# A change to a kernel

A Trainium2 kernel in raw Bass. Each change is traced through the code before it is run; then its result is given, and at the end why.

## The inputs

From the reference program:

~~~python
D_MODEL = 1024
BATCH = 1
SEQ = 2048
DEPTH = 1
D_MIX = D_MODEL
HEAD_DIM = 64
W_A = D_MIX // 4
W_B = D_MIX // 4
W_C = D_MIX - W_A - W_B
N_HEADS_A = W_A // HEAD_DIM
N_Q_HEADS = W_C // HEAD_DIM
GQA_GROUP = 4
N_KV_HEADS = N_Q_HEADS // GQA_GROUP
KV_W = N_KV_HEADS * HEAD_DIM
CHUNK = 128
CONV_WIDTH = 31
CONV_PAD = CONV_WIDTH // 2
WINDOW = 128
BLOCK = 128
N_BUCKETS = 32
MAX_DISTANCE = 128
LN_EPS = 1e-5
NEG_INF = -1e30
DEEPNORM_ALPHA = (2 * DEPTH) ** 0.25
DEEPNORM_BETA = (8 * DEPTH) ** -0.25
SPLITS = (W_A, W_A, W_A,
          W_B, W_B, W_B,
          W_C, KV_W, KV_W, W_C)
D_IN = 3 * W_A + 3 * W_B + 2 * W_C + 2 * KV_W
ATTN_WIDTH = 3 * D_MODEL // 4
N_ATTN_HEADS = ATTN_WIDTH // HEAD_DIM
CONV_WIDTH_2 = D_MODEL - ATTN_WIDTH
MIX_WIDTH = ATTN_WIDTH + CONV_WIDTH_2
IN_WIDTH = 4 * ATTN_WIDTH + 4 * CONV_WIDTH_2
CONV_K = 3
DILATED_PATTERNS = ((128, 1), (512, 4), (2048, 16))
ROPE_THETA = 10000.0
NORM_EPS = 1e-6
_drawn_inputs = setup_inputs
def setup_inputs(seed=0):
    out = dict(first_inputs(seed))
    for name, value in second_inputs(seed + 1).items():
        if name != "x":
            out[name + "_2"] = value
    return out
def setup_inputs(seed=0):
    import zlib
    import numpy as np
    out = dict(_drawn_inputs(seed))
    spreads = {}
    factors = {'gmlp_ln_g': 7.308,
     'gmlp_ln_b': 8.0,
     'b_spatial': 3.601,
     'conv_b': 8.0,
     'conv_ln_g': 6.17,
     'conv_ln_b': 8.0,
     'attn_sink': 64.0,
     'rel_bias': 3.238,
     'norm_pre_g_2': 3.735,
     'norm_post_g_2': 46.444}
    for name, (base, spread) in spreads.items():
        noise = np.random.default_rng([zlib.crc32(name.encode()), seed]).standard_normal(out[name].shape)
        drawn = base * np.exp(spread * noise) if base else spread * noise
        out[name] = __import__('jax').numpy.asarray(drawn.astype(out[name].dtype))
    for name, factor in factors.items():
        out[name] = (out[name] * factor).astype(out[name].dtype)
    return out
~~~

## The kernel

This version passes the check below. Parts that the changes do not touch are left out, as marked.

~~~python
import itertools
import concourse.bass as bass
from concourse import mybir
F32 = mybir.dt.float32
FR = mybir.dt.float32r
FH = mybir.dt.float16
BF = mybir.dt.bfloat16
ALU = mybir.AluOpType
ACT = mybir.ActivationFunctionType
S, D = 2048, 1024
NT = S // 128
NEG = -1e30
LN_EPS = 1e-5
# ... lines 14 to 19 stand in the diff
class Sem:
    def __init__(self, h):
        self.h, self.n, self.base = h, 0, 0
    def up(self, by=1):
        self.n += by
        return self.h, by
    def at(self, k):
        return self, (self.base + k if k > 0 else 0)
    def now(self):
        return self, self.n
# ... lines 30 to 32 left out
    def wait_ge(self, sem, value):
        if self.seen.get(sem, 0) < value:
            self.seen[sem] = value
            self.e.wait_ge(sem.h, value)
def two_block_program(nc, A, out, ctx, stack):
    pe, act, dve, pool, sp = (Engine(e) for e in (nc.tensor, nc.scalar, nc.vector, nc.gpsimd, nc.sync))
# ... lines 39 to 42 left out
    def sem(name):
        if name not in named:
            kind = kind_of(name)
            old = spare.get(kind)
            named[name] = old.pop() if old else Sem(ctx.enter_context(nc.semaphore(f"{name}_{next(serial)}")))
            named[name].base = named[name].n
        return named[name]
    def sems(name, n):
        return [sem(f"{name}{i}") for i in range(n)]
# ... lines 52 to 66 left out
    def scratch(name, shape, dt=F32):
        return nc.dram_tensor("scr_" + name, shape, dt, kind="Internal").ap()
    def f(ap):
        return ap.bitcast(F32)
    def sb(name, shape, dt=F32, scope=ctx):
        return scope.enter_context(nc.sbuf_tensor(name, shape, dt))
    def sbs(name, n, shape, dt=F32, scope=ctx):
        return [sb(f"{name}{i}", shape, dt, scope) for i in range(n)]
    banks = [ctx.enter_context(nc.psum_tensor(f"bank{i}", [128, 512], F32)) for i in range(8)]
    bank_free = [(sem("p_mm"), 0)] * 8
    class Banks:
        def __init__(self, ids):
            self.ids, self.n = ids, 0
        def take(self, freed):
            b = self.ids[self.n % len(self.ids)]
            self.n += 1
            before, bank_free[b] = bank_free[b], freed
            return banks[b], before
    ident = sb("ident", [128, 128])
    sink = sb("sink", [128, 8])
    gT = sb("gT", [128, 8])
    bT = sb("bT", [128, 8])
    g2T = sb("g2T", [128, 8])
# ... lines 90 to 92 left out
    cw2 = sb("cw2", [128, 2, 3])
# ... lines 94 to 97 left out
    FIRST, REST = (c_first, 48), (c_rest, 128)
    POWER = (g_set, 1)
    def sp_first_constants():
        for dst, src in ((ident[:], A["c_ident"]), (gT[:], A["ln_in_g"].rearrange("(t p) -> p t", p=128)),
                         (bT[:], A["ln_in_b"].rearrange("(t p) -> p t", p=128))):
            nc.sync.dma_start(dst, src, allow_slow_non_contiguous=True).then_inc(*c_first.up(16))
    def sp_other_constants():
        pairs = [(sink[:], A["attn_sink"].partition_broadcast(128).rearrange("p a h -> p (a h)")),
                 (g2T[:], A["norm_pre_g_2"].rearrange("(t p) -> p t", p=128)),
                 (bs[:], A["b_spatial"][0].rearrange("h i -> i h")),
                 (cb[:], A["conv_b"][0].rearrange("(c p) -> p c", p=128))]
# ... lines 109 to 111 left out
        for dst, src in pairs:
# ... lines 113 to 115 left out
        ins = None
# ... lines 117 to 186 left out
    def norm_stage(tag, scope, src, gain, shift, gain_ready, x_ready, late, xh, xl, keep, wts, outs, heads, ones):
# ... lines 188 to 199 left out
        vr = sbs(f"{tag}vr", 2, [128, 512], F32, scope)
# ... lines 201 to 205 left out
        work = [("load", 0)]
# ... lines 207 to 219 left out
        for item in work:
# ... lines 221 to 235 left out
        def sp_fetch(g):
            for t in range(4):
# ... lines 238 to 245 stand in the diff
                dve.wait_ge(*x_in[t].at(16 * (g + 1)))
# ... lines 247 to 413 left out
        d_z, d_cg, d_tap, d_si, d_ug, d_row = sem("d_z"), sem("d_cg"), sem("d_tap"), sem("d_si"), sem("d_ug"), sem("d_row")
        fbuf, tbuf = sbs("s1s", 3, [128, 512], F32, scope), sbs("s1st", 2, [128, 512], F32, scope)
        ain, acc = sb("ain", [128, S + 30], scope=scope), sb("acc", [128, S], scope=scope)
# ... lines 417 to 419 left out
        work, taps, n_bias, n_conv, n_ug = [], [], 0, -1, -1
# ... lines 421 to 444 left out
        for at, item in enumerate(work):
# ... lines 446 to 616 left out
        d_si, d_st, d_nm, d_ws, d_vl, d_sp, d_cb = (sem("d_" + n) for n in ("si", "st", "nm", "ws", "vl", "sp", "cb"))
# ... lines 618 to 624 left out
        rows = {n: sb("row" + n, [128, 256], scope=scope) for n in ("ag", "ab", "cg", "cb")}
        work, open_ = [], [["ws", 0, 0]]
# ... lines 627 to 656 left out
        for at, item in enumerate(work):
# ... lines 658 to 750 left out
                    nc.vector.scalar_tensor_tensor(fbuf[i % 2][:], tbuf[t][:], 1.0, plan["bank", 1, i][0][:], ALU.add, ALU.mult).then_inc(*d_si.up())
# ... lines 752 to 867 left out
        kT = [sb(f"kT{n}", [128, S], FR, scope) for n in ("A", "B", "l")]
# ... lines 869 to 872 left out
        sm, pr = sbs("sm", 3, [128, 384], F32, scope), sbs("pr", 5, [128, 384], F32, scope)
        pth, ptl = sbs("pth", 4, [128, 384], FH, scope), sbs("ptl", 4, [128, 384], FH, scope)
        mx = sbs("mx", 3, [128, 5, 8], F32, scope)
        wo = OutWeights("wo", scope, A["w_out"][0], 128, 1, wo_hi, wo_lo)
        q_in, g_in, k_in, b_in, v_in = sems("q", 2), sems("cg", 3), sems("k1", 4), sems("b1", 4), sems("v1", 4)
        p_s, p_pt, p_o = sem("p_s"), sem("p_pt"), sem("p_o")
        a_ph, a_ex, a_sk = sem("a_ph"), sem("a_ex"), sem("a_sk")
        d_mx, d_pl, d_nm, d_y, d_ns = sem("d_mx"), sem("d_pl"), sem("d_nm"), sem("d_y"), sem("d_ns")
        g_y, g_w = sem("g_y"), sem("g_w")
        wo.split_by(g_w, 2)
        N = 8 * NT
        units = []
        sbk, tbk, obk = Banks([0, 1, 2, 3]), Banks([4, 5]), Banks([6, 7])
# ... lines 886 to 1052 left out
    def project_stage(scope, Y, wo):
# ... lines 1054 to 1057 left out
        xr = sbs("xr", 5, [128, D], F32, scope)
        st, mv, rs = sb("stP", [128, 5, 12], scope=scope), sb("mvP", [128, 5, 2], scope=scope), sb("rsP", [128, 5], scope=scope)
        y_in, x_in, x_out, c_in, x_last = sems("yin", 3), sems("xr", 5), sems("xo", 5), sem("ld0"), sem("x1last")
        p_tr, p_mm = sem("p_tr"), sem("p_mm")
        a_yh = sem("a_yh")
        d_yl, d_rs, d_z, d_st, d_fn = sem("d_yl"), sem("d_rs"), sem("d_z"), sem("d_st"), sem("d_fn")
        g_bc, g_rs, g_pw, g_fn = sem("g_bc"), sem("g_rs"), sem("g_pw"), sem("g_fn")
        tbk, mbk = Banks([0, 1, 2, 3]), Banks([4, 5, 6, 7])
        t_bank, m_bank = {}, {}
        for n in range(NT):
# ... lines 1068 to 1073 stand in the diff
                pe.wait_ge(*before)
                pe.wait_ge(*y_in[n % 3].at(16 * (n // 3 + 1)))
                for c in range(4):
                    src = yin[n % 3][:, 128 * c:128 * c + 128] if h == 0 else Y[:, n, 128 * c:128 * c + 128]
                    ins = nc.tensor.transpose(bank[:, 128 * c:128 * c + 128], src, ident[:])
                ins.then_inc(*p_tr.up())
        def pe_program():
            pe_turn(0)
            for n in range(NT):
# ... lines 1083 to 1086 left out
                for h in range(2):
# ... lines 1088 to 1091 left out
                    products(bank[:], lambda c: (yh[:, c, :], yl[:, c, :]), lambda c: (wo.hi[:, c, cs], wo.lo[:, c, cs]), 8).then_inc(*p_mm.up())
        def act_program():
            for n in range(NT):
                for h in range(2):
                    act.wait_ge(*p_tr.at(2 * n + h + 1))
# ... lines 1097 to 1103 stand in the diff
        def dve_turn(n):
# ... lines 1105 to 1170 left out
        def sp_program():
# ... lines 1172 to 1175 left out
            sp_fetch(2)
# ... lines 1177 to 1183 stand in the diff
        pool_program()
# ... lines 1185 to 1191 stand in the diff
        p_mm, a_q, a_qh, d_rp, d_ql = sem("p_mm"), sem("a_q"), sem("a_qh"), sem("d_rp"), sem("d_ql")
        hbuf, lbuf = sbs("s2sh", 2, [128, 512], FR, scope), sbs("s2sl", 2, [128, 512], FR, scope)
        cosT, sinT = sb("cosT", [128, S], scope=scope), sb("sinT", [128, S], scope=scope)
        qf, qr = sbs("qf", 3, [128, 512], F32, scope), sbs("qr", 2, [128, 512], F32, scope)
        bk, tiles = Banks(range(8)), []
        for n in range(6):
            dst, r0, scale = ((q2h, q2l), 256 * n, -0.125) if n < 3 else ((k2h, k2l), 256 * (n - 3), 1.0)
# ... lines 1199 to 1203 left out
        N = len(tiles)
# ... lines 1205 to 1220 left out
        def act_split(m):
            act.wait_ge(*d_rp.at(3 * m + 3))
            act.wait_ge(*h_out[m % 2].at(16 * (m // 2)))
            act.wait_ge(*d_ql.at(m - 1))
            nc.scalar.activation(hbuf[m % 2][:], qf[m % 3][:], ACT.Copy).then_inc(*a_qh.up())
# ... lines 1226 to 1242 stand in the diff
        def sp_store(m):
            x = tiles[m]
            dh, dl = (d[x["r"]:x["r"] + 128, x["c"]:x["c"] + 512] for d in x["dst"])
            sp.wait_ge(*a_qh.at(m + 1))
            nc.sync.dma_start(dh, f(hbuf[m % 2][:])).then_inc(*h_out[m % 2].up(16))
# ... lines 1248 to 1268 left out
    def gate_stage(scope, wts, first, xh, xl):
        begin()
        s_out, h_out, l_out = sems("sf", 3), sems("sh", 2), sems("sl", 2)
        p_mm = sem("p_mm")
        a_hc, a_t, a_bh = sem("a_hc"), sem("a_t"), sem("a_bh")
# ... lines 1274 to 1280 stand in the diff
        for n, (what, c) in enumerate(kinds):
# ... lines 1282 to 1295 left out
        def pe_program():
            for x in tiles:
# ... lines 1298 to 1300 left out
                pe_dense(x["kind"], x["step"], x["g"], first + x["n"], wts, xh, xl, bank).then_inc(*p_mm.up())
        def act_program():
# ... lines 1303 to 1312 stand in the diff
                    nc.scalar.activation(tbuf[x["t"]][:], bank[:], ACT.Tanh, scale=0.5).then_inc(*a_t.up())
                    if what == "bt":
# ... lines 1315 to 1317 left out
                        nc.scalar.activation(hbuf[(k - 1) % 2][:], tbuf[x["t"]][:], ACT.Copy).then_inc(*a_bh.up())
        def dve_program():
            for x in tiles:
                bank, what, k, c = x["bank"][0], x["what"], x["k"], x["c"]
# ... lines 1322 to 1341 stand in the diff
                    nc.vector.tensor_tensor(acc[:, s:s + 512], bank[:], acc[:, s:s + 512], ALU.mult).then_inc(*d_bg.up())
                elif what == "bt":
                    tb, hb, lb = tbuf[x["t"]], hbuf[(k - 1) % 2], lbuf[(k - 1) % 2]
                    dve.wait_ge(*a_t.at(x["tk"]))
                    nc.vector.scalar_tensor_tensor(tb[:], tb[:], 1.0, bank[:], ALU.add, ALU.mult).then_inc(*d_bs.up())
# ... lines 1347 to 1378 left out
        pe_program()
# ... lines 1380 to 1402 stand in the diff
            nb = NT // d
            for g in range(16):
# ... lines 1405 to 1410 stand in the diff
            t = len(mixes)
            mixes.append(dict(j=j, q=quarter, final=final, by=by, t=t))
            mixing.append([t, [None] * delay + ["A"] + [None] * (3 if j < 5 else 0) + list("BCDEFG")])
        def mix_on(most, list_):
            for entry in mixing[:most]:
                part_ = entry[1].pop(0)
                if part_:
                    list_.append(("mix", entry[0], part_))
                if part_ == "G":
                    mixed[mixes[entry[0]]["j"], mixes[entry[0]]["q"]] = entry[0]
                if not entry[1]:
                    mixing.remove(entry)
        pair_parts, loading = [], []
        work += [("pair", 0, 4, k) for k in range(10)] + [("values", 0)] + [("pair", 0, 4, k) for k in range(10, 40)]
        def step(s):
# ... lines 1426 to 1431 left out
            if 0 <= s - 4 < N:
                work.append(("rest", s - 4))
            if 0 <= s - 6 < N:
# ... lines 1435 to 1457 stand in the diff
        def fetch_on(s_):
            while (5, s_ // 4) not in mixed:
                mix_on(2, later)
# ... lines 1461 to 1464 left out
        for n in range(NT):
# ... lines 1466 to 1469 left out
            if n + 2 < NT:
                fetch_on(n + 2)
            later.append(("project", n))
            mix_on(2, later)
# ... lines 1474 to 1479 stand in the diff
        OPS = {"B": 3, "D": 5, "F": 4, "G": 6}
        for item in work + later:
# ... lines 1482 to 1491 stand in the diff
                x = units[item[1]]
                if x["g"] % 2 == 0:
                    on_act = x["d"] < 16 and x["g"] % 4 == 2
                    n_row[not on_act] += 1
                    o_bank = obk.take(a_row.at(n_row[0]) if on_act else d_row.at(n_row[1]))
# ... lines 1497 to 1503 stand in the diff
                if part_ == "A":
                    m["slot"], m["k"] = len(mix_order) % 2, len(mix_order)
# ... lines 1506 to 1509 left out
                if part_ in OPS:
                    mix_n[m["by"]] += OPS[part_]
                    after[item[1], part_] = (g_mix if m["by"] == "pool" else d_mix).at(mix_n[m["by"]])
                if part_ == "G":
# ... lines 1514 to 1530 stand in the diff
            src = [kept[m["j"] % 2][:, 4 * m["q"]:4 * m["q"] + 4, :], c[:, :, 0, :], c[:, :, 1, :]]
            heads = [x[:, :, 0:130].rearrange("p t (h c) -> p t h c", h=2) for x in src]
            return src, heads, ce[k][:, 3], [ce[k][:, n] for n in range(3)], cd[k]
        def mix_ops(eng, e, m, part_, done):
# ... lines 1535 to 1554 left out
            elif part_ == "G":
# ... lines 1556 to 1562 left out
                e.tensor_tensor(V[0], V[0], V[2], ALU.add).then_inc(*done.up())
                gv = gt[m["slot"]][:].rearrange("p t (h c) -> p t h c", h=2)
                eng.wait_ge(*done.now())
                eng.wait_ge(*g_in[m["slot"]].at(16 * (m["k"] // 2 + 1)))
                e.tensor_tensor(gv, V[0], gv, ALU.mult).then_inc(*done.up())
        def mix_dst(m):
            return y2[512 * m["q"]:512 * m["q"] + 512, 128 * m["j"]:128 * m["j"] + 128].rearrange("(t p) c -> p t c", p=128)
        def pe_unit(item):
            if item[0] == "scores":
                u, x = item[1], units[item[1]]
# ... lines 1573 to 1590 stand in the diff
                w, p = x["w"], pr[u % 4]
                bank, before = x["t"]
                pe.wait_ge(*before)
                pe.wait_ge(*a_ex.at(2 * u + 2))
                for hh in range(2):
                    for c in range(x["nk"]):
                        ins = nc.tensor.transpose(bank[:, w * hh + 128 * c:w * hh + 128 * c + 128], p[:, hh, 128 * c:128 * c + 128], ident[:])
# ... lines 1598 to 1617 left out
        def act_unit(item):
# ... lines 1619 to 1636 left out
            elif item[0] == "mix" and item[2] == "C":
                m = mixes[item[1]]
                act.wait_ge(*after[item[1], "B"])
                nc.scalar.activation(ce[m["slot"]][:, 0:3], ce[m["slot"]][:, 0:3], ACT.Exp).then_inc(*a_mix.up())
        def dve_unit(item):
            if item[0] == "scores":
                u, x = item[1], units[item[1]]
                w, row = x["w"], row_of(x)
# ... lines 1645 to 1653 stand in the diff
                w = 2 * x["w"]
                dve.wait_ge(*a_ph.at(u + 1))
                nc.vector.scalar_tensor_tensor(ptl[u % 3][:, 0:w], x["t"][0][:, 0:w], PSCALE, pth[u % 3][:, 0:w], ALU.mult, ALU.subtract).then_inc(*d_pl.up())
# ... lines 1657 to 1662 left out
            elif item[0] == "mix":
                m, part_ = mixes[item[1]], item[2]
                src, _, M, _, _ = mix_views(m)
                if part_ == "B":
# ... lines 1667 to 1673 left out
                    dve.wait_ge(*d_min.now())
                    nc.vector.tensor_tensor(M, M, src[2][:, :, 130:132], ALU.min).then_inc(*d_min.up())
                elif part_ == "E":
                    dve.wait_ge(*after[item[1], "D"])
                    nc.vector.reciprocal(M, M).then_inc(*d_rec.up())
# ... lines 1679 to 1685 stand in the diff
                    if item[2] == "G":
                        pool.wait_ge(*after[item[1], "G"])
                        nc.gpsimd.dma_start(mix_dst(m), gt[m["slot"]][:]).then_inc(*yp[m["slot"]].up(16))
        def sp_unit(item):
            if item[0] == "pair":
                _, j, parts, k = item
                c, hh, part_ = k // 10, k % 10 // 5, k % 5
                cols = slice(S // parts * c, S // parts * c + S // parts)
                done = q0_in[c] if parts > 1 else qk_in[j % 2]
                rows, own, buf = slice(128 * j + 64 * hh, 128 * j + 64 * hh + 64), slice(64 * hh, 64 * hh + 64), qk[j % 2]
                half = slice(64 * (part_ // 2), 64 * (part_ // 2) + 64)
# ... lines 1697 to 1703 stand in the diff
                    nc.sync.dma_start(f(buf[2 + hh][half, cols]), k2h[rows, cols]).then_inc(*done.up(16))
# ... lines 1705 to 1742 stand in the diff
            elif item[0] == "mix" and item[2] == "G" and mixes[item[1]]["by"] == "dve":
# ... lines 1744 to 1755 stand in the diff
        wait_all(hand_over([g_mix, *yp, *cm_in, *g_in]))
        scope.__exit__(None, None, None)
        with stack() as sc:
# ... lines 1759 to 1762 left out
            xr, ybuf = sbs("x2r", 3, [128, D], F32, sc), sbs("yo", 3, [128, D], F32, sc)
# ... lines 1764 to 1852 left out
            def sp_out(item):
                if item[0] == "fetch":
# ... lines 1855 to 1861 left out
                    for dst, src in zip(yt[n % 3], (c2h, c2l)):
                        nc.sync.dma_start(f(dst[:, 6:8, :]), src[:, rows].rearrange("(c p) s -> p c s", p=128)).then_inc(*t_in[n % 3].up(16))
                    sp.wait_ge(*g_y2.at(n - 2))
                    nc.sync.dma_start(xr[n % 3][:], x1[rows, :]).then_inc(*x_in[n % 3].up(16))
                elif item[0] == "split" and item[1] + 2 < wp.n:
                    wp.sp_load(item[1] + 2)
# ... lines 1868 to 1874 stand in the diff
                sp_out(item)
# ... lines 1876 to 1895 left out
    x1 = scratch("x1", [S, D])
    toep, biasd = scratch("toep", [8, 512]), scratch("biasd", [128, 8, 384])
    q2h, q2l = scratch("q2h", [768, S]), scratch("q2l", [768, S])
    k2h, k2l = scratch("k2h", [768, S]), scratch("k2l", [768, S])
# ... lines 1900 to 1906 stand in the diff
    AU, AV, AG, BA, BB, BG, CQ, CK, CV, CG = 0, 256, 512, 768, 1024, 1280, 1536, 2048, 2176, 2304
# ... lines 1908 to 1918 left out
    def queries(p0):
        def dst(i):
            r, c = 128 * (p0 + i // 4), 512 * (i % 4)
            return qh[r:r + 128, c:c + 512], ql[r:r + 128, c:c + 512]
        return dst
    with stack() as sc:
# ... lines 1925 to 1931 stand in the diff
            wait_all(hand_over())
        with stack() as s2:
            spatial_stage(s2, wts, 9, xh, xl)
            wait_all(hand_over())
    with stack() as s1:
        Y = sb("Y", [128, NT, 512], scope=s1)
        wo_hi, wo_lo = (sb("wo" + n, [128, 8, D], FR, s1) for n in "hl")
        with stack() as sc:
# ... lines 1940 to 1946 stand in the diff
    chunks2 += [chunk("f", [(H2, 128), (C2, 128)]), chunk("f", [(B2, 128), (GC2, 128)]), chunk("n", [(G2, 256)]),
                chunk("f", [(H2 + 128, 128), (C2 + 128, 128)]), chunk("f", [(B2 + 128, 128), (GC2 + 128, 128)]),
                chunk("n", [(G2 + 256, 256)]), chunk("n", [(G2 + 512, 256)])]
    def values(c):
        return lambda i: v23[256 * i:256 * i + 256, 4 * VW * c:4 * VW * c + 4 * VW].rearrange("(u p) c -> p u c", p=128)
    with stack() as sc:
# ... lines 1953 to 1959 stand in the diff
            wait_all(hand_over())
        with stack() as s2:
# ... lines 1962 to 2002 left out
~~~

## The check

Each version is built for the chip and then run in the instruction-level simulator with its race detector on. The run must end, and the outputs must be finite and agree with the reference within bounds. A version can fail by a data race, a semaphore race, a deadlock, NaN or inf, wrong values, a read of memory that it has not written, or a refusal by the build. The simulator fills memory that was never written with NaN and refuses most reads of bytes that still belong to an earlier tile.

## Change 1, to the kernel above

~~~diff
--- before.py
+++ after.py
@@ -14,6 +14,7 @@
 RMS_EPS = 1e-6
 DEEPNORM = 2 ** 0.25
 PATTERNS = (1, 4, 16)
+STRIPES = {1: 16, 4: 4, 16: 1}
 PSCALE = 1024.0
 VW = 194
 PW = 132
@@ -238,8 +239,9 @@
                 r = (4 * g + t) * 128
                 if g > 0:
                     sp.wait_ge(*p_tr.at(8 * g))
-                elif x_ready is not None:
-                    sp.wait_ge(*x_ready[t])
+                elif t == 0:
+                    for token in x_ready:
+                        sp.wait_ge(*token)
                 nc.sync.dma_start(xs[t][:], src[r:r + 128, :]).then_inc(*x_in[t].up(16))
         def dve_scale(g):
             for t in range(4):
@@ -1068,6 +1070,8 @@
             for h in range(2):
                 t_bank[n, h] = tbk.take(d_yl.at(2 * n + h + 1))
                 m_bank[n, h] = mbk.take(d_z.at(2 * n + h + 1))
+        def x1_rows(n):
+            return x1.rearrange("(r t l) c -> t l r c", r=16, t=NT)[n]
         def pe_turn(n):
             for h in range(2):
                 bank, before = t_bank[n, h]
@@ -1097,7 +1101,7 @@
                     act.wait_ge(*p_mm.at(2 * (n - 2)))
                     nc.scalar.activation(yt[n % 3][0][:, 4 * h:4 * h + 4, :], t_bank[n, h][0][:].rearrange("p (k s) -> p k s", k=4), ACT.Copy).then_inc(*a_yh.up())
             act.wait_ge(*d_fn.at(NT + 2))
-            nc.scalar.dma_start(x1[128 * (NT - 1):S, :], xr[(NT - 1) % 5][:]).then_inc(*x_last.up(16))
+            nc.scalar.dma_start(x1_rows(NT - 1), xr[(NT - 1) % 5][:]).then_inc(*x_last.up(16))
         def dve_residual(n):
             dve.wait_ge(*x_in[n % 5].at(16 * (n // 5 + 1)))
             nc.vector.tensor_scalar(xr[n % 5][:], xr[n % 5][:], mu_in[:, n:n + 1], rs_in[:, n:n + 1], ALU.subtract, ALU.mult).then_inc(*d_rs.up())
@@ -1177,7 +1181,7 @@
             for n in range(NT):
                 if n > 0:
                     sp.wait_ge(*g_fn.at(2 * n))
-                    nc.sync.dma_start(x1[128 * (n - 1):128 * n, :], xr[(n - 1) % 5][:]).then_inc(*x_out[(n - 1) % 5].up(16))
+                    nc.sync.dma_start(x1_rows(n - 1), xr[(n - 1) % 5][:]).then_inc(*x_out[(n - 1) % 5].up(16))
                 if n + 3 < NT:
                     sp_fetch(n + 3)
         sp_program()
@@ -1185,7 +1189,7 @@
         dve_program()
         act_program()
         pe_program()
-        return [(x_out[t], x_out[t].base + 16) for t in range(4)]
+        return [s.now() for s in (*x_out, x_last)]
     def rope_stage(scope, wts, first, xh, xl):
         begin()
         h_out, l_out, r_in, c_in = sems("sh", 2), sems("sl", 2), sems("qr", 2), sem("ld0")
@@ -1226,17 +1230,18 @@
         def dve_program():
             for m in range(N):
                 x = tiles[m]
-                c, q, r = x["c"], qf[m % 3], qr[m % 2]
+                q, r = (b[:].rearrange("p (r l) -> p r l", r=4) for b in (qf[m % 3], qr[m % 2]))
+                cos, sin = (b[:].rearrange("p (l r) -> p r l", r=16)[:, 4 * x["g"]:4 * x["g"] + 4, :] for b in (cosT, sinT))
                 dve.wait_ge(*a_q.at(m + 1))
                 dve.wait_ge(*r_in[m % 2].at(64 * (m // 2 + 1)))
                 dve.wait_ge(*c_in.at(32))
-                nc.vector.tensor_tensor(q[:], q[:], cosT[:, c:c + 512], ALU.mult).then_inc(*d_rp.up())
-                nc.vector.tensor_tensor(r[:], r[:], sinT[:, c:c + 512], ALU.mult).then_inc(*d_rp.up())
+                nc.vector.tensor_tensor(q, q, cos, ALU.mult).then_inc(*d_rp.up())
+                nc.vector.tensor_tensor(r, r, sin, ALU.mult).then_inc(*d_rp.up())
                 dve.wait_ge(*d_rp.now())
-                nc.vector.tensor_tensor(q[:], q[:], r[:], ALU.add).then_inc(*d_rp.up())
+                nc.vector.tensor_tensor(q, q, r, ALU.add).then_inc(*d_rp.up())
                 dve.wait_ge(*a_qh.at(m + 1))
                 dve.wait_ge(*l_out[m % 2].at(16 * (m // 2)))
-                nc.vector.scalar_tensor_tensor(lbuf[m % 2][:], q[:], 1.0, f(hbuf[m % 2][:]), ALU.mult, ALU.subtract).then_inc(*d_ql.up())
+                nc.vector.scalar_tensor_tensor(lbuf[m % 2][:], qf[m % 3][:], 1.0, f(hbuf[m % 2][:]), ALU.mult, ALU.subtract).then_inc(*d_ql.up())
         def pool_program():
             for n in range(6):
                 wts.pool_split(first + n + 1)
@@ -1274,7 +1279,8 @@
         d_z, d_hc, d_cv, d_bg, d_bs, d_bl, d_si = (sem("d_" + n) for n in ("z", "hc", "cv", "bg", "bs", "bl", "si"))
         fbuf, tbuf = sbs("s3s", 3, [128, 512], F32, scope), sbs("s3st", 2, [128, 512], F32, scope)
         hbuf, lbuf = sbs("s3sh", 2, [128, 512], FR, scope), sbs("s3sl", 2, [128, 512], FR, scope)
-        uin, acc = sb("uin", [128, S + 2], scope=scope), sb("acc2", [128, S], scope=scope)
+        uin, acc = sb("uin", [128, 18, 128], scope=scope), sb("acc2", [128, S], scope=scope)
+        taps = uin[:].rearrange("p r l -> p (r l)")
         kinds = (("hc", 0), ("bg", 0), ("gate", 0), ("hc", 1), ("bg", 1), ("gate", 1), ("gate", 2))
         bk, tiles, t_n, t_free = Banks(range(8)), [], 0, [(p_mm, 0)] * 2
         count = dict.fromkeys(("ha", "hd", "ba", "bt", "gate"), 0)
@@ -1303,10 +1309,10 @@
             for x in tiles:
                 bank, what, k = x["bank"][0], x["what"], x["k"]
                 if what == "ha":
-                    s = 2 + 512 * (x["i"] % 4)
+                    i4 = 4 * (x["i"] % 4)
                     act.wait_ge(*p_mm.at(x["mm"]))
                     act.wait_ge(*d_cv.at(3 * x["c"]))
-                    nc.scalar.activation(uin[:, s:s + 512], bank[:], ACT.Copy).then_inc(*a_hc.up())
+                    nc.scalar.activation(uin[:, 2 + i4:6 + i4, :], bank[:].rearrange("p (r l) -> p r l", r=4), ACT.Copy).then_inc(*a_hc.up())
                 elif what in ("bt", "gate"):
                     act.wait_ge(*p_mm.at(x["mm"]))
                     act.wait_ge(*x["t_before"])
@@ -1322,20 +1328,24 @@
                 s = 512 * (x["i"] % 4)
                 if what == "ha" and x["i"] == 0:
                     dve.wait_ge(*d_cv.at(3 * c))
-                    nc.vector.memset(uin[:, 0:2], 0.0).then_inc(*d_z.up())
+                    nc.vector.memset(uin[:, 0:2, 0:1], 0.0).then_inc(*d_z.up())
                 elif what == "hd":
                     dve.wait_ge(*p_mm.at(x["mm"]))
                     dve.wait_ge(*a_hc.at(k))
-                    nc.vector.tensor_tensor(uin[:, 2 + s:514 + s], bank[:], uin[:, 2 + s:514 + s], ALU.mult).then_inc(*d_hc.up())
+                    i4 = 4 * (x["i"] % 4)
+                    own = uin[:, 2 + i4:6 + i4, :]
+                    nc.vector.tensor_tensor(own, bank[:].rearrange("p (r l) -> p r l", r=4), own, ALU.mult).then_inc(*d_hc.up())
                     if x["i"] == 7:
                         dve.wait_ge(*d_hc.now())
                         dve.wait_ge(*d_z.now())
+                        nc.vector.tensor_copy(uin[:, 0:2, 1:128], uin[:, 16:18, 0:127]).then_inc(*d_z.up())
+                        dve.wait_ge(*d_z.now())
                         dve.wait_ge(*REST)
                         dve.wait_ge(*d_bl.at(4 * c))
-                        nc.vector.tensor_scalar(acc[:], uin[:, 0:S], cw2[:, c, 0:1], None, ALU.mult).then_inc(*d_cv.up())
+                        nc.vector.tensor_scalar(acc[:], taps[:, 0:S], cw2[:, c, 0:1], None, ALU.mult).then_inc(*d_cv.up())
                         for m in range(1, 3):
                             dve.wait_ge(*d_cv.now())
-                            nc.vector.scalar_tensor_tensor(acc[:], uin[:, m:m + S], cw2[:, c, m:m + 1], acc[:], ALU.mult, ALU.add).then_inc(*d_cv.up())
+                            nc.vector.scalar_tensor_tensor(acc[:], taps[:, 128 * m:128 * m + S], cw2[:, c, m:m + 1], acc[:], ALU.mult, ALU.add).then_inc(*d_cv.up())
                 elif what == "ba":
                     dve.wait_ge(*p_mm.at(x["mm"]))
                     dve.wait_ge(*d_cv.at(3 * c + 3))
@@ -1380,23 +1390,25 @@
     def dilated_stage(late_scope, out_dst):
         begin()
         kept = sbs("kept", 2, [128, NT, PW], F32, late_scope)
+        part_rows = sbs("prow", 2, [128, NT, PW], F32, late_scope)
         cm, gt = sbs("cm", 2, [128, 4, 2, PW], F32, late_scope), sbs("gt", 2, [128, 4, 128], F32, late_scope)
         ce, cd = sbs("ce", 2, [128, 4, 4, 2], F32, late_scope), sbs("cd", 2, [128, 4, 4, 2], F32, late_scope)
         wp = OutWeights("wp", late_scope, A["w_out_2"], 256, 2, None, None)
         scope = stack().__enter__()
-        qk = [[sb(f"qk{n}{i}", [128, S], FR, scope) for n in ("qA", "qB", "kA", "kB", "lA", "lB")] for i in range(2)]
+        qk = [[sb(f"qk{n}{i}", [128, S], FR, scope) for n in ("qA", "qB", "kA", "kB", "l")] for i in range(2)]
+        qd = [sbs(f"qd{i}", 2, [128, 4, 128], FR, scope) for i in range(3)]
         vr = sbs("v2", 2, [128, 16, 2 * VW], BF, scope)
-        ob = sbs("ob", 4, [128, 4, PW], F32, scope)
         sm, pr = sbs("s2m", 3, [128, 2, 256], F32, scope), sbs("p2r", 4, [128, 2, 256], F32, scope)
         pth, ptl = sbs("p2h", 3, [128, 512], FH, scope), sbs("p2l", 3, [128, 512], FH, scope)
-        mask2 = sb("mask2", [128, 256], scope=scope)
-        m_in, qk_in, q0_in, v_in, o_out = sem("ld0"), sems("qk", 2), sems("qk0", 4), sems("v2", 2), sems("ob", 4)
+        mask = {d: sb(f"mask{d}", [128, 256], scope=scope) for d in PATTERNS}
+        m_in, qk_in, q0_in, v_in, o_out = sem("ld0"), sems("qk", 2), sems("qk0", 4), sems("v2", 2), sems("ob", 2)
         cm_in, g_in, yp, yo = sems("cm", 2), sems("gt", 2), sems("yp", 2), sems("yo", 2)
         p_s, p_pt, p_o = sem("p_s"), sem("p_pt"), sem("p_o")
         a_ph, a_ex, a_row, a_mix = sem("a_ph"), sem("a_ex"), sem("a_row"), sem("a_mix")
-        d_mx, d_pl, d_row, d_min, d_rec, d_mix = (sem("d_" + n) for n in ("mx", "pl", "row", "min", "rec", "mix"))
-        g_zero, g_mix = sem("g_zero"), sem("g_mix")
-        pairs = [(j, d) for j in range(6) for d in (PATTERNS if j < 5 else PATTERNS[::-1])]
+        d_mx, d_pl, d_row, d_min, d_rec, d_mix, d_mask = (sem("d_" + n) for n in ("mx", "pl", "row", "min", "rec", "mix", "mask"))
+        g_q, g_mix = sem("g_q"), sem("g_mix")
+        ORDER = PATTERNS[::-1]
+        pairs = [(j, d) for j in range(6) for d in (ORDER if j < 5 else ORDER[::-1])]
         N = 16 * len(pairs)
         units = []
         for n, (j, d) in enumerate(pairs):
@@ -1405,6 +1417,10 @@
                 r, b = g // nb, g % nb
                 nk = 2 if b else 1
                 units.append(dict(n=n, j=j, d=d, g=g, r=r, b=b, nk=nk, w=128 * nk, v0=r * nb + b - nk + 1))
+        fours = [u for u in range(0, N, 4) if units[u]["d"] < 16]
+        for n, u in enumerate(fours):
+            for x in units[u:u + 4]:
+                x["of4"] = n
         work, later, mixing, n_mix = [], [], [], 0
         mixes, mixed = [], {}
         def mix(j, quarter, final, delay, by, list_):
@@ -1435,23 +1451,25 @@
                 work.append(("gather", s - 6))
                 x = units[s - 6]
                 j, d, g = x["j"], x["d"], x["g"]
-                if g == 15 and d == 16 and j < 5:
+                if g == 15 and d == 1 and j < 5:
                     for quarter in range(4):
                         mix(j, quarter, quarter == 3, 9 * quarter, "pool", work)
-                if j == 5 and d == 1 and g % 4 == 3:
+                if j == 5 and d == 16 and g % 4 == 3:
                     mix(j, g // 4, False, 0, "pool" if g == 3 else "dve", work)
         for s in range(N):
             n, g = s // 16, s % 16
             j, d = pairs[n]
             step(s)
-            mix_on(2 if (j, d) == (5, 1) else 4, work)
+            mix_on(2 if (j, d) == (5, 16) else 4, work)
             if g == 6 and n + 1 < len(pairs):
                 work.append(("values", n + 1))
-            if g == 7 and d == 1:
+            if s % 2 == 0 and s - s % 4 + 8 in fours:
+                work.append(("reorder", s - s % 4 + 8, s % 4 // 2))
+            if g == 7 and d == 16:
                 loading = [("pair", j + 1, 1, k) for k in range(10)] if j + 1 < 6 else []
             if (j, d, g) == (5, 4, 0):
                 work += [("weights", 0), ("weights", 1)]
-            if (g + 16 * PATTERNS.index(d) if d < 16 else 0) >= 8 and g % 2 == 0 and loading:
+            if (g + 16 * ORDER.index(d) if d > 1 else 0) >= 8 and g % 2 == 0 and loading:
                 work.append(loading.pop(0))
         for s in range(N, N + 6):
             step(s)
@@ -1474,6 +1492,7 @@
             mix_on(2, later)
         later.append(("finish", NT - 1))
         sbk, tbk, obk = Banks([0, 1, 2, 3]), Banks([4, 5]), Banks([6, 7])
+        ob_n, ob_free, parts_at = [0, 0], [], {}
         n_ob, n_row, row_at, o_bank, values_at, v_n = 0, [0, 0], {}, None, {}, [0, 0]
         after, mix_n, stored, y_n = {}, {"pool": 0, "dve": 0}, {}, {"pool": [0, 0], "dve": [0, 0]}
         mix_order, min_n, act_n = {}, 0, 0
@@ -1482,10 +1501,13 @@
             if item[0] == "scores":
                 x = units[item[1]]
                 x["s"] = sbk.take(d_mx.at(2 * item[1] + 2))
-                if x["d"] > 1:
-                    if x["g"] % 4 == 0:
-                        n_ob += 1
+                if x["d"] < 16:
+                    n_ob += x["g"] == 0
                     x["ob"] = n_ob - 1
+                    if x["g"] == 0:
+                        ob_free.append(o_out[x["ob"] % 2].at(ob_n[x["ob"] % 2]))
+                        ob_n[x["ob"] % 2] += 16 * STRIPES[x["d"]]
+                        parts_at.setdefault(x["j"], []).append(o_out[x["ob"] % 2].at(ob_n[x["ob"] % 2]))
             elif item[0] == "turn":
                 units[item[1]]["t"] = tbk.take(d_pl.at(item[1] + 1))
             elif item[0] == "gather":
@@ -1497,7 +1519,7 @@
                 x["o"], x["row_by"], x["rows"] = o_bank, on_act, (a_row.at(n_row[0]), d_row.at(n_row[1]))
             elif item[0] == "values":
                 n = item[1]
-                v_n[n % 2] += 16 * (4 if pairs[n][1] == 4 else 1)
+                v_n[n % 2] += 16 * STRIPES[pairs[n][1]]
                 values_at[n] = v_in[n % 2].at(v_n[n % 2])
             elif item[0] == "mix":
                 m, part_ = mixes[item[1]], item[2]
@@ -1514,17 +1536,22 @@
                     y_n[m["by"]][m["slot"]] += 16
                     stored[item[1]] = (yp if m["by"] == "pool" else yo)[m["slot"]].at(y_n[m["by"]][m["slot"]])
         mix_of = {(m["j"], m["q"]): m["t"] for m in mixes}
+        def blocks(x, d):
+            return x.rearrange("p (r t l) -> p t r l", t=NT, l=8 * d)
+        def stripes(x, d):
+            return x.rearrange("(r t l) c -> r l t c", t=NT, l=8 * d)
         def before_row(x):
-            if x["d"] == 1:
+            if x["d"] == 16:
                 return after[mix_of[x["j"] - 2, 3], "G"] if x["j"] >= 2 else d_mx.at(0)
-            return o_out[x["ob"] % 4].at(16 * (x["ob"] // 4))
+            return ob_free[x["ob"]]
+        def out_of(x):
+            return kept[x["j"] % 2] if x["d"] == 16 else part_rows[x["ob"] % 2]
         def row_of(x):
-            return kept[x["j"] % 2][:, x["g"], :] if x["d"] == 1 else ob[x["ob"] % 4][:, x["g"] % 4, :]
+            return out_of(x)[:, x["g"], :]
         def rows_of(x):
-            g = x["g"]
-            return kept[x["j"] % 2][:, g - 1:g + 1, 0:130] if x["d"] == 1 else ob[x["ob"] % 4][:, g % 4 - 1:g % 4 + 1, 0:130]
+            return out_of(x)[:, x["g"] - 1:x["g"] + 1, 0:130]
         def own_rows(m):
-            n = next(n for n, p in enumerate(pairs) if p == (m["j"], 1))
+            n = next(n for n, p in enumerate(pairs) if p == (m["j"], 16))
             return 16 * n + (15 if m["j"] < 5 else 4 * m["q"] + 3)
         def mix_views(m):
             c, k = cm[m["slot"]], m["slot"]
@@ -1573,18 +1600,20 @@
                 j, d, w, buf = x["j"], x["d"], x["w"], qk[x["j"] % 2]
                 bank, before = x["s"]
                 if j == 0:
-                    for c in range(x["g"] // 4 + 1 if d == 1 else 4):
+                    for c in range(x["g"] // 4 + 1 if d == 16 else 4):
                         pe.wait_ge(*q0_in[c].at(160))
                 else:
                     pe.wait_ge(*qk_in[j % 2].at(160 * ((j + 1) // 2)))
-                pe.wait_ge(*g_zero.at(4))
+                if d < 16:
+                    pe.wait_ge(*g_q.at(2 * (x["of4"] + 1)))
                 pe.wait_ge(*before)
-                q0, k0 = x["r"] + d * 128 * x["b"], x["r"] + d * 128 * (x["b"] - x["nk"] + 1)
-                qc, kc = slice(q0, q0 + d * 127 + 1, d), slice(k0, k0 + d * (w - 1) + 1, d)
+                g, k0 = x["g"], x["g"] - x["nk"] + 1
                 for hh in range(2):
-                    dst = bank[:, 256 * hh:256 * hh + w]
-                    nc.tensor.matmul(dst, buf[hh][:, qc], buf[2 + hh][:, kc], start=True, stop=False)
-                    ins = nc.tensor.matmul(dst, buf[hh][:, qc], buf[4 + hh][:, kc], start=False, stop=True)
+                    dst = bank[:, 256 * hh:256 * hh + w].rearrange("p (t r l) -> p t r l", t=x["nk"], l=8 * d)
+                    q = buf[hh][:, 128 * g:128 * g + 128] if d == 16 else qd[x["of4"] % 3][hh][:, g % 4, :]
+                    own = slice(64 * hh, 64 * hh + 64)
+                    nc.tensor.matmul(dst, q, blocks(buf[2 + hh][:], d)[:, k0:g + 1], start=True, stop=False)
+                    ins = nc.tensor.matmul(dst, q[own], blocks(buf[4][:], d)[own, k0:g + 1], start=False, stop=True)
                 ins.then_inc(*p_s.up())
             elif item[0] == "turn":
                 u, x = item[1], units[item[1]]
@@ -1645,9 +1674,9 @@
                 dve.wait_ge(*p_s.at(u + 1))
                 dve.wait_ge(*a_ex.at(2 * (u - 2)))
                 dve.wait_ge(*before_row(x))
-                dve.wait_ge(*m_in.at(16))
+                dve.wait_ge(*d_mask.at(2))
                 for hh in range(2):
-                    nc.vector.tensor_tensor_reduce(sm[u % 3][:, hh, 0:w], x["s"][0][:, 256 * hh:256 * hh + w], mask2[:, 256 - w:256], 1.0, -NEG,
+                    nc.vector.tensor_tensor_reduce(sm[u % 3][:, hh, 0:w], x["s"][0][:, 256 * hh:256 * hh + w], mask[x["d"]][:, 256 - w:256], 1.0, -NEG,
                                                    ALU.add, ALU.min, row[:, 130 + hh:131 + hh]).then_inc(*d_mx.up())
             elif item[0] == "rest":
                 u, x = item[1], units[item[1]]
@@ -1679,7 +1708,16 @@
                 if m["by"] == "dve" and part_ in OPS:
                     mix_ops(dve, nc.vector, m, part_, d_mix)
         def pool_unit(item):
-            if item[0] == "mix":
+            if item[0] == "reorder":
+                _, u, hh = item
+                x = units[u]
+                j, d, g, n = x["j"], x["d"], x["g"], x["of4"]
+                if n >= 3:
+                    pool.wait_ge(*p_s.at(fours[n - 3] + 4))
+                for token in [q.at(160) for q in q0_in] if j == 0 else [qk_in[j % 2].at(160 * ((j + 1) // 2))]:
+                    pool.wait_ge(*token)
+                nc.gpsimd.tensor_copy(qd[n % 3][hh][:].rearrange("p t (r l) -> p t r l", l=8 * d), blocks(qk[j % 2][hh][:], d)[:, g:g + 4]).then_inc(*g_q.up())
+            elif item[0] == "mix":
                 m = mixes[item[1]]
                 if m["by"] == "pool" and item[2] in OPS:
                     mix_ops(pool, nc.gpsimd, m, item[2], g_mix)
@@ -1697,7 +1735,7 @@
                 if j >= 2:
                     sp.wait_ge(*p_s.at(48 * (j - 1)))
                 if part_ == 4:
-                    nc.sync.dma_start(f(buf[4 + hh][own, cols]), k2l[rows, cols]).then_inc(*done.up(16))
+                    nc.sync.dma_start(f(buf[4][own, cols]), k2l[rows, cols]).then_inc(*done.up(16))
                 elif part_ % 2 == 0:
                     nc.sync.dma_start(f(buf[hh][half, cols]), (q2h, q2l)[hh ^ (part_ // 2)][rows, cols]).then_inc(*done.up(16))
                 else:
@@ -1705,38 +1743,32 @@
             elif item[0] == "values":
                 n = item[1]
                 j, d = pairs[n]
-                nb, c = NT // d, 2 * VW * j
+                c = 2 * VW * j
                 if n >= 2:
                     sp.wait_ge(*p_o.at(16 * (n - 1)))
-                if d == 16:
-                    nc.sync.dma_start(vr[n % 2][:], v23.rearrange("(p r) c -> p r c", r=16)[:, :, c:c + 2 * VW]).then_inc(*v_in[n % 2].up(16))
-                else:
-                    view = v23.rearrange("(b p r) c -> r p b c", p=128, r=d)
-                    for r in range(d):
-                        nc.sync.dma_start(vr[n % 2][:, r * nb:r * nb + nb, :], view[r][:, :, c:c + 2 * VW]).then_inc(*v_in[n % 2].up(16))
+                for r in range(STRIPES[d]):
+                    nc.sync.dma_start(vr[n % 2][8 * d * r:8 * d * r + 8 * d, :, :], stripes(v23[:, c:c + 2 * VW], d)[r]).then_inc(*v_in[n % 2].up(16))
             elif item[0] == "weights":
                 wp.sp_load(item[1])
             elif item[0] == "gather":
                 u, x = item[1], units[item[1]]
                 j, d, g = x["j"], x["d"], x["g"]
-                if g % 4 == 3 and d > 1:
-                    p = part[PATTERNS.index(d) - 1][j]
-                    dst = (p.rearrange("(b p r) c -> r p b c", p=128, r=4)[g // 4] if d == 4 else
-                           p.rearrange("(p r) c -> p r c", r=16)[:, g - 3:g + 1, :])
+                if g == 15 and d < 16:
                     for token in x["rows"]:
                         sp.wait_ge(*token)
                     sp.wait_ge(*d_mx.at(2 * u + 2))
-                    nc.sync.dma_start(dst, ob[x["ob"] % 4][:]).then_inc(*o_out[x["ob"] % 4].up(16))
+                    for r in range(STRIPES[d]):
+                        nc.sync.dma_start(stripes(part[d][j], d)[r], out_of(x)[8 * d * r:8 * d * r + 8 * d, :, :]).then_inc(*o_out[x["ob"] % 2].up(16))
             elif item[0] == "mix" and item[2] == "A":
                 m = mixes[item[1]]
                 j, q, k, slot = m["j"], m["q"], m["k"], m["slot"]
                 rows = slice(512 * q, 512 * q + 512)
-                for i in range(4):
-                    sp.wait_ge(*o_out[i].at(16 * (2 * j + 2)))
+                for token in parts_at[j]:
+                    sp.wait_ge(*token)
                 if k >= 2:
                     sp.wait_ge(*after[mix_order[k - 2], "G"])
-                for n in range(2):
-                    nc.sync.dma_start(cm[slot][:, :, n, :], part[n][j][rows, :].rearrange("(t p) c -> p t c", p=128)).then_inc(*cm_in[slot].up(16))
+                for n, d in enumerate((4, 1)):
+                    nc.sync.dma_start(cm[slot][:, :, n, :], part[d][j][rows, :].rearrange("(t p) c -> p t c", p=128)).then_inc(*cm_in[slot].up(16))
                 if k >= 2:
                     sp.wait_ge(*stored[mix_order[k - 2]])
                 nc.sync.dma_start(gt[slot][:], sg2[rows, 128 * j:128 * j + 128].rearrange("(t p) c -> p t c", p=128)).then_inc(*g_in[slot].up(16))
@@ -1744,12 +1776,14 @@
                 m = mixes[item[1]]
                 sp.wait_ge(*after[item[1], "G"])
                 nc.sync.dma_start(mix_dst(m), gt[m["slot"]][:]).then_inc(*yo[m["slot"]].up(16))
-        def pool_zeros():
-            for buf in qk:
-                for hh in range(2):
-                    nc.gpsimd.memset(f(buf[4 + hh][64 - 64 * hh:128 - 64 * hh, :]), 0.0).then_inc(*g_zero.up())
-        nc.sync.dma_start(mask2[:], A["c_mask2"]).then_inc(*m_in.up(16))
-        pool_zeros()
+        nc.sync.dma_start(mask[16][:], A["c_mask2"]).then_inc(*m_in.up(16))
+        for d in (4, 1):
+            for r in range(STRIPES[d]):
+                nc.sync.dma_start(sm[d // 4][8 * d * r:8 * d * r + 8 * d, 0, :], A["c_mask2"].rearrange("(l r) k -> r l k", r=STRIPES[d])[r]).then_inc(*m_in.up(16))
+        dve.wait_ge(*m_in.at(16 * 21))
+        for d in (4, 1):
+            nc.vector.tensor_copy(mask[d][:].rearrange("p (t r l) -> p t r l", t=2, l=8 * d),
+                                  sm[d // 4][:, 0, :].rearrange("p (t l r) -> p t r l", t=2, l=8 * d)).then_inc(*d_mask.up())
         for program in (sp_unit, pool_unit, dve_unit, act_unit, pe_unit):
             for item in work:
                 program(item)
@@ -1868,7 +1902,7 @@
                 elif item[0] == "finish":
                     n = item[1]
                     sp.wait_ge(*g_y2.at(n + 1))
-                    nc.sync.dma_start(out_dst[128 * n:128 * n + 128, :], ybuf[n % 3][:]).then_inc(*o2_out[n % 3].up(16))
+                    nc.sync.dma_start(out_dst.rearrange("(l r) c -> r l c", r=16)[n], ybuf[n % 3][:]).then_inc(*o2_out[n % 3].up(16))
             nc.sync.dma_start(pg[:], A["norm_post_g_2"].partition_broadcast(128)).then_inc(*pg_in.up(16))
             for item in later:
                 sp_unit(item)
@@ -1900,7 +1934,7 @@
     v23 = scratch("v23", [S, 12 * VW], BF)
     sg2 = scratch("sg2", [S, 768])
     c2h, c2l = scratch("c2h", [256, S]), scratch("c2l", [256, S])
-    part = [[scratch(f"part{i}_{j}", [S, PW]) for j in range(6)] for i in range(2)]
+    part = {d: [scratch(f"part{d}_{j}", [S, PW]) for j in range(6)] for d in (4, 1)}
     y2 = scratch("y2", [S, 768])
     def chunk(kind, cols, fast=False, scale=1.0):
         return dict(kind=kind, cols=cols, fast=fast, scale=scale)
@@ -1925,7 +1959,7 @@
         xh, xl = sb("xh", [128, 8, S], FR, sc), sb("xl", [128, 8, S], FR, sc)
         wts = Weights("w1", sc, A["w_in"][0], chunks1)
         with stack() as s2:
-            norm_stage("a", s2, x, gT, bT, FIRST, None, False, xh, xl, True, wts, (keys_or_values, queries(0), queries(2)), (4, 2), False)
+            norm_stage("a", s2, x, gT, bT, FIRST, (), False, xh, xl, True, wts, (keys_or_values, queries(0), queries(2)), (4, 2), False)
             wait_all(hand_over())
         with stack() as s2:
             conv_stage(s2, wts, 3, xh, xl)
@@ -1940,7 +1974,7 @@
             wo = window_stage(sc, Y, wo_hi, wo_lo)
             wait_all(hand_over())
         with stack() as sc:
-            x1_first = project_stage(sc, Y, wo)
+            x1_done = project_stage(sc, Y, wo)
     Q2, K2, V2, G2, H2, B2, C2, GC2 = 0, 768, 1536, 2304, 3072, 3328, 3584, 3840
     chunks2 = [chunk("n", [(V2 + 256 * c, 256)], True) for c in range(3)]
     chunks2 += [chunk("f", [(at + 256 * c, 256)]) for at in (Q2, K2) for c in range(3)]
@@ -1953,7 +1987,7 @@
         xh, xl = sb("xh2", [128, 8, S], FR, sc), sb("xl2", [128, 8, S], FR, sc)
         wts = Weights("w2", sc, A["w_in_2"], chunks2)
         with stack() as s2:
-            norm_stage("b", s2, x1, g2T, None, REST, x1_first, True, xh, xl, False, wts, [values(c) for c in range(3)], (2, 4), True)
+            norm_stage("b", s2, x1, g2T, None, REST, x1_done, True, xh, xl, False, wts, [values(c) for c in range(3)], (2, 4), True)
             wait_all(hand_over())
         with stack() as s2:
             rope_stage(s2, wts, 3, xh, xl)
~~~

### Trace

1. The hunks, in order.
- `STRIPES = {1: 16, 4: 4, 16: 1}` is added.
- `norm_stage`: all `x_ready` tokens are waited once, at g=0, t=0.
- `project_stage`: x1 is stored through `x1_rows`, and every `x_out` plus `x_last` is returned.
- Rope: `cosT`/`sinT` are read with stride 16.
- Gate: `uin` becomes [128,18,128], a wrap copy is added, and taps step by 128.
- Dilated stage: `part_rows`, `qd`, three masks and one `l` buffer; `ob` and the zero memsets go; pair order is reversed; `reorder` items run on Pool; value and partial DMAs go by stripe; `o_out` shrinks to 2 semaphores.
- Output: stored rows are permuted back. `part` becomes a dict.

2. x1 layout. `"(r t l) c -> t l r c"` has r=16, t=16, l=8. Partition p=16l+r of block n goes to row 128r+8n+l. Token s therefore lands at 128(s%16)+s//16. Token 0 goes to 0, token 17 to 129, token 2047 to 2047, so the map is one to one. The destination is [8,16,1024] against a [128,1024] source. Element count and order agree: l is outer, r inner. The SBUF side keeps partitions in dim 0, as the Trainium skill's DMA page requires. Whether the builder insists on equal ranks is not printed.

3. Does the next stage read x1 before all of it lands? Block 0 now needs rows from all 16 stores. `[s.now() for s in (*x_out, x_last)]` is taken after all programs are issued, so it holds final counts. SP waits on all six before its first x1 load, and later loads follow on the same queue. The first norm passes `()`, over which the loop is empty. Ordered.

4. Rope. Columns 512g.. hold r=4g..4g+3 and l=0..127. The cosine view `"p (l r) -> p r l"` sliced at `4*x["g"]` yields column 16l+r, the token itself. Tile key `g` is set in left-out lines. `lbuf` reads flat `qf` after `a_qh`, which followed `d_rp`. Correct.

5. Convolution. Row r+2 of `uin` holds residue r, and tap m reads row r+m, token 16l+r+m-2. For r=0, m=0, l=5 that is token 78 = 16·4+14, kept in row 16, column 4. The copy `uin[:, 0:2, 1:128] <- uin[:, 16:18, 0:127]` puts it at row 0, column 5. Column 0 is zeroed by the memset. Is the copy early? It stands after waits on `d_hc.now()` and `d_z.now()`, and a new `d_z.now()` guards the taps. For c=1 the memset and the Act writes wait for `d_cv` at 3. The last tap reads 256..2303, exactly 18·128. Closed.

6. Block geometry. `blocks(x, d)` uses l=8d. For d=4, g=4r+b, token r+4i+512b sits at 512(i%4)+128r+32b+i//4, which is stripe i%4, t=g, l=i//4. For d=1 it is 128(i%16)+8b+i//16, again t=g. For d=16 it is 128g+i. Scores use `k0:g+1`, and `v0` = g-nk+1 agrees. Value stripes put (r,l) on partition 8d·r+l, matching the transposed probability order.

7. Masks. Query partition 8d·r+l must take source row l·R+r; `"(l r) k -> r l k"` gives that, and the key side `"p (t l r) -> p t r l"` does the same per half. DMAs number 1+4+16=21, the waited 16·21. DVE scores wait `d_mask.at(2)`, so staging in `sm[0]` and `sm[1]` is read before overwriting. Act reads `sm` only later.

8. Score products. For hh=0 `buf[0]` has q-high on 0..63 and q-low on 64..127; for hh=1 the halves swap. `q[own]` is thus q-high in both cases. `buf[4]` has k-low of each head in its own half, written by `part_ == 4`. K=64 at start 0 or 64 is legal. Dropping the other half drops only products with zeros. Does hh=1's start spoil hh=0? The PSUM page says only bits are cleared, and hh=0's pair is complete. No unwritten bytes are read despite the removed memsets.

9. Reorder. The first group is u=16: s=8 emits hh 0, s=10 emits hh 1. The next, u=20, comes at s=12,14. PE waits `g_q.at(2*(of4+1))`: 2, then 4. For n=3 (u=28) Pool waits `p_s.at(20)`, all four units of group 0; at s=20 units 0..19 already precede it in order. The three `qd` slots are safe. Last trip: j=5 begins with d=1 at u=240, reordered at s=232,234. Is qk[1] loaded? Loads come at d=16 g=8,10,12,14 and d=4 g=0..10, ten in all, so yes. Reloading qk waits `p_s.at(48*(j-1))`; PE had waited `g_q` before those units, so Pool's reads are covered.

10. Partial rows. `n_ob` rises at g=0 of each d<16 pair: (0,4) is 0, (0,1) is 1, (5,1) is 10, (5,4) is 11. `o_out[0]` reaches 64 and `o_out[1]` 256 after j=0. `ob_free` holds the previous count, waited in `before_row` ahead of the first `d_mx` write. The g=15 gather waits both row counters and `d_mx.at(2u+2)`, so all 132 columns are written. Store and `parts_at` counts agree. (4,4)'s store is issued near s=229, before (5,1) needs the slot at 240; no cycle.

11. Mix. `kept` holds d=16, first for j<5, last for j=5, mirroring the former role of d=1. Quarter q reads g=4q..4q+3, which are positions 512q... `parts_at[5]` is ready before (5,16) gathers. For j=0, quarter 3 takes 27+1+3+6=37 steps from about 53, before u=96 reuses `kept[0]`. The mix's own row wait is left out; it goes through `own_rows`, renamed to 16.

12. Values. The counter adds 16·STRIPES per pair: 16, 64, 256, matching the loop of DMAs. Only full totals are waited on, so partial completions cannot satisfy a wait. Reuse waits `p_o.at(16*(n-1))`.

13. Output. Block n holds positions 128n+l, tokens 16l+n; `"(l r) c -> r l c"[n]` selects those. y2, sg2, c2 and x1 all use position order.

14. Space. Growth is qd 12288 + part_rows 16896 + masks 2048 - l buffers 16384 - ob 8448 = 6400 bytes. Printed dilated buffers sum to 189440 of about 212992. `wp` and parts of the final stage are left out, and `part_rows` also adds 16896 there, so a total cannot be formed.

15. Weighing. No race, cycle or index fault emerges. The riskiest new access is PE's read of `qd`, closed by `g_q.at(2*(of4+1))` and `p_s.at(fours[n - 3] + 4)`. What remains is a build risk: final-stage space and the rank difference in the x1 store. The forecast is a pass.

Verdict before the run: it passes the check (chance of passing: 80 in 100).

### Result

The version failed with a data race.

~~~text
PsumBankConflict: PSUM bank conflict (core 0): PE WRITE(bank0) and the earlier PE WRITE(bank0) both use PSUM bank 0, partitions 0-31, and nothing orders them: the earlier instruction is PE instruction #11535 and engine PE is only synchronized with PE instructions through #11533. PSUM collision: two Tensor Engine matmuls from different row tiles (stationary operands at SBUF partitions 0 and 64, tiling mode 64x128) write the same PSUM bank quadrant (partitions 0-127 and 0-127) without ordering. The PE array runs different row tiles of one tiling mode concurrently; on trn2 this is NRT error 1004 (PSUM_COLLISION) at 4 or more fp32 columns per matmul and silently wrong sums at 1-2 columns.
Prior Instruction I-25449 :  PE Matmult out=[dt.float32@bank0_set:[[512, 128], [1, 128]]] in=[dt.float32r@qkl0_set:[[2048, 64], [1, 128]], dt.float32r@qkqA0_set:[[2048, 64], [1, 128]]] start_tensor_calc=False stop_tensor_calc=True tile_size=(64, 128) tile_position=(0, 0) 
Current Instruction I-25451 :  PE Matmult out=[dt.float32@bank0_set+256:[[512, 128], [1, 128]]] in=[dt.float32r@qkl0_set+131072:[[2048, 64], [1, 128]], dt.float32r@qkqB0_set+131072:[[2048, 64], [1, 128]]] start_tensor_calc=False stop_tensor_calc=True tile_size=(64, 128) tile_position=(64, 0)  update:S[p_mm_18]++1
~~~

## Trying a fix

Both matmuls named are the low-part products of one unit, as `qkqA0`, `qkqB0` and `qkl0` show. The diff narrowed them to `q[own]` and `blocks(buf[4][:], d)[own, ...]`. For hh=0 `own` is partitions 0-63, tile_position (0, 0); for hh=1 it is 64-127, position (64, 0). Both outputs are in `bank`: columns 0-127 and, at +256, 256-383. Their quadrants coincide, and no wait stands between them. Step 8 weighed the bits and K=64, but not two row tiles in one bank. A repair can separate the banks or order the writes. Restored zero halves cost 16384 bytes. One bank per head keeps the shared `l` buffer and needs no semaphore. Reuse then meets the same row tile, after DVE's `d_mx`. No other printed place narrows a product this way.

~~~diff
--- before.py
+++ after.py
@@ -1501,5 +1501,5 @@
             if item[0] == "scores":
                 x = units[item[1]]
-                x["s"] = sbk.take(d_mx.at(2 * item[1] + 2))
+                x["s"] = [sbk.take(d_mx.at(2 * item[1] + hh + 1)) for hh in range(2)]
                 if x["d"] < 16:
                     n_ob += x["g"] == 0
@@ -1599,5 +1599,4 @@
                 u, x = item[1], units[item[1]]
                 j, d, w, buf = x["j"], x["d"], x["w"], qk[x["j"] % 2]
-                bank, before = x["s"]
                 if j == 0:
                     for c in range(x["g"] // 4 + 1 if d == 16 else 4):
@@ -1607,8 +1606,9 @@
                 if d < 16:
                     pe.wait_ge(*g_q.at(2 * (x["of4"] + 1)))
-                pe.wait_ge(*before)
+                for _, before in x["s"]:
+                    pe.wait_ge(*before)
                 g, k0 = x["g"], x["g"] - x["nk"] + 1
                 for hh in range(2):
-                    dst = bank[:, 256 * hh:256 * hh + w].rearrange("p (t r l) -> p t r l", t=x["nk"], l=8 * d)
+                    dst = x["s"][hh][0][:, 0:w].rearrange("p (t r l) -> p t r l", t=x["nk"], l=8 * d)
                     q = buf[hh][:, 128 * g:128 * g + 128] if d == 16 else qd[x["of4"] % 3][hh][:, g % 4, :]
                     own = slice(64 * hh, 64 * hh + 64)
@@ -1677,5 +1677,5 @@
                 dve.wait_ge(*d_mask.at(2))
                 for hh in range(2):
-                    nc.vector.tensor_tensor_reduce(sm[u % 3][:, hh, 0:w], x["s"][0][:, 256 * hh:256 * hh + w], mask[x["d"]][:, 256 - w:256], 1.0, -NEG,
+                    nc.vector.tensor_tensor_reduce(sm[u % 3][:, hh, 0:w], x["s"][hh][0][:, 0:w], mask[x["d"]][:, 256 - w:256], 1.0, -NEG,
                                                    ALU.add, ALU.min, row[:, 130 + hh:131 + hh]).then_inc(*d_mx.up())
             elif item[0] == "rest":
~~~

Head 0 now uses banks 0 and 2, head 1 banks 1 and 3, so the two row tiles never share a bank. Unit u+2 reuses unit u's banks after `d_mx` has counted each head's read. That wait points two units back, to an item earlier in `work`, so no cycle should arise. No space or semaphore is added. The risks are a left-out use of `x["s"]` and a second fault in the many other hunks, hidden until now. Chance of passing: 82 in 100.

The patched version passed the check.

The run bears the cause out: with one bank per head the report is gone and no second fault shows; the patched version was not run on a chip. The patch cures the fault, since no bank meets both row tiles. It gives up depth: PE's scores of unit u+2 now wait for DVE's reads of unit u, where unit u+4 did. PE waiting on its own semaphore between the heads' K=64 products would be another place to mend.

## Why change 1 failed

The deciding rule is in the message and on the Trainium skill's PSUM page: two TensorE writes from different row tiles of one tiling mode may not meet in one bank and quadrant, and queue order alone does not keep them apart.

Before the change both products used all 128 rows, since the zeroed half of `buf[4 + hh]` filled the contraction, so there was one row tile.

On a chip the page measures the collision as error 1004. Whether the full-height product between the two would keep them apart in time is not settled by the pages and was not run.

The trace in hindsight. Step 8 went wrong. It stood at the right lines and wrote "K=64 at start 0 or 64 is legal", then asked only whether hh=1's `start=True` clears the bits of hh=0, and answered that the pair of hh=0 "is complete". The row tiles and the bank of the two K=64 writes were never compared. The printed lines showed it: `dst = bank[:, 256 * hh:256 * hh + w]` puts both heads in one bank.

Step 15 repeated the error with "No race, cycle or index fault emerges", and put the remaining risk on space and operand ranks. Recounts of the space figures in step 14 (189440 and 6400 bytes) and of the `g_q` and `p_s` values in step 9 hold. The patched version passed with the final-stage space and the x1 store unchanged, so neither build risk was real.

To carry over. When a change shortens a matmul's contraction to a slice of partitions such as `q[own]`, list the row tile, PSUM bank and quadrants of every nearby matmul; two different row tiles of one tiling mode that write one bank and quadrant need separate banks or quadrants or a real ordering, and the check asks for this even with another matmul issued between them.
